# A change to a kernel

A Trainium2 kernel in raw Bass. Each change is traced through the code before it is run; then its result is given, and at the end why.

## The inputs

From the reference program:

~~~python
D_MODEL = 1024
BATCH = 1
SEQ = 1024
DEPTH = 1
DEC_BATCH = 1
DEC_SEQ = 32
PAST_LEN = 512
CHUNK = 64
N_META = 16
D_RG = 1024
N_RG_HEADS = 16
RG_HEAD_DIM = D_RG // N_RG_HEADS
RG_CONV = 4
RG_C = 8.0
D_CV = 1024
CV_CONV = 31
D_MIX = D_RG + D_CV
D_IN = 2 * D_RG + 3 * D_CV
EPS = 1e-6
kernel_name = 'hymba_rglru_conformer_stream_step'
_drawn_inputs = setup_inputs
def setup_inputs(seed: int = 0) -> dict:
    key = jax.random.key(seed)
    ks = jax.random.split(key, 24)
    f32 = jnp.float32
    nrm = lambda k, s, sc: jax.random.normal(k, s, f32) * sc
    u = jax.random.uniform(ks[12], (DEPTH, D_RG), f32, 0.9, 0.999)
    a0 = u ** (1.0 / RG_C)
    lam = jnp.log(a0) - jnp.log1p(-a0)
    return {
        'x_prompt': nrm(ks[0], (BATCH, SEQ, D_MODEL), 1.0),
        'x_sample': nrm(ks[1], (DEC_BATCH, DEC_SEQ, D_MODEL), 1.0),
        'state_rg_h': nrm(ks[2], (DEPTH, DEC_BATCH, D_RG), 0.5),
        'state_rg_conv': nrm(ks[3], (DEPTH, DEC_BATCH, RG_CONV - 1, D_RG), 1.0),
        'state_cv_conv': nrm(ks[4], (DEPTH, DEC_BATCH, CV_CONV - 1, D_CV), 0.5),
        'meta_tokens': nrm(ks[5], (N_META, D_MODEL), 1.0),
        'pre_norm_g': 1.0 + nrm(ks[6], (DEPTH, D_MODEL), 0.02),
        'w_in': nrm(ks[7], (DEPTH, D_MODEL, D_IN), D_MODEL ** -0.5),
        'rg_conv_w': nrm(ks[8], (DEPTH, RG_CONV, D_RG), RG_CONV ** -0.5),
        'rg_conv_b': nrm(ks[9], (DEPTH, D_RG), 0.02),
        'rg_wa': nrm(ks[10], (DEPTH, N_RG_HEADS, RG_HEAD_DIM, RG_HEAD_DIM), RG_HEAD_DIM ** -0.5),
        'rg_ba': nrm(ks[11], (DEPTH, D_RG), 0.02),
        'rg_wx': nrm(ks[13], (DEPTH, N_RG_HEADS, RG_HEAD_DIM, RG_HEAD_DIM), RG_HEAD_DIM ** -0.5),
        'rg_bx': nrm(ks[14], (DEPTH, D_RG), 0.02),
        'rg_lambda': lam,
        'cv_conv_w': nrm(ks[15], (DEPTH, CV_CONV, D_CV), CV_CONV ** -0.5),
        'cv_conv_b': nrm(ks[16], (DEPTH, D_CV), 0.02),
        'cv_ln_g': 1.0 + nrm(ks[17], (DEPTH, D_CV), 0.02),
        'cv_ln_b': nrm(ks[18], (DEPTH, D_CV), 0.02),
        'cv_w_pw2': nrm(ks[19], (DEPTH, D_CV, D_CV), D_CV ** -0.5),
        'cv_b_pw2': nrm(ks[20], (DEPTH, D_CV), 0.02),
        'w_out': nrm(ks[21], (DEPTH, D_MIX, D_MODEL), D_MIX ** -0.5),
        'post_norm_g': 1.0 + nrm(ks[22], (DEPTH, D_MODEL), 0.02),
    }
def setup_inputs(seed=0):
    import zlib
    import numpy as np
    out = dict(_drawn_inputs(seed))
    spreads = {}
    factors = {'rg_ba': 8.0,
     'rg_bx': 8.0,
     'cv_conv_b': 2.737,
     'cv_ln_g': 4.788,
     'cv_ln_b': 5.623,
     'cv_b_pw2': 3.459,
     'post_norm_g': 3.99}
    for name, (base, spread) in spreads.items():
        noise = np.random.default_rng([zlib.crc32(name.encode()), seed]).standard_normal(out[name].shape)
        drawn = base * np.exp(spread * noise) if base else spread * noise
        out[name] = __import__('jax').numpy.asarray(drawn.astype(out[name].dtype))
    for name, factor in factors.items():
        out[name] = (out[name] * factor).astype(out[name].dtype)
    return out
~~~

## The kernel

This version passes the check below. Parts that the changes do not touch are left out, as marked.

~~~python
from contextlib import ExitStack
import numpy as np
import concourse.bass as bass
from concourse import mybir
from concourse.alu_op_type import AluOpType as ALU
F32 = mybir.dt.float32
F32R = mybir.dt.float32r
ACT = mybir.ActivationFunctionType
P = 128
D = 1024
KT = D // P
META, SEQ, DEC = 16, 1024, 32
T = META + SEQ + DEC
TO = SEQ + DEC
EPS = 1e-6
XCH = [(0, 358), (358, 358), (716, 356)]
OCH = 352
assert sum(n for _, n in XCH) == T and 3 * OCH == TO
RW = 4
RPAD = RW - 1
R_SAMPLE_IN = RPAD + META + SEQ + RPAD
R_LEN = 1080
R_CH = R_LEN // 3
# ... lines 24 to 26 left out
CW = 31
CPAD = CW - 1
V_SAMPLE_IN = CPAD + META + SEQ + CPAD
V_IN = V_SAMPLE_IN + DEC
C_LEN = SEQ + CPAD + DEC
C_SAMPLE = SEQ + CPAD
C_CH = C_LEN // 3
# ... lines 34 to 37 left out
Q_CW, Q_BA, Q_BX, Q_SP, Q_NSP = PAR, PAR + CW, PAR + CW + 1, PAR + CW + 2, PAR + CW + 3
PARQ = Q_NSP + 1
O_HP, O_HS, O_RP, O_RS, O_CP, O_CS = 0, 1, 2, 5, 8, 38
NOUT = O_CS + CPAD
# ... lines 42 to 44 left out
ORDER = {s: i for i, s in enumerate(SECTIONS)}
# ... lines 46 to 48 left out
X_BANK = [0, 2, 6]
LAST_GR_BANK = [7, 0, 3]
PW_BANK = [4, 0]
# ... lines 52 to 58 left out
YCH = [(0, 384), (384, 384), (768, 288)]
def build(nc, x_prompt, x_sample, state_rg_h, state_rg_conv, state_cv_conv, meta_tokens, pre_norm_g,
          w_in, rg_conv_w, rg_conv_b, rg_wa, rg_ba, rg_wx, rg_bx, rg_lambda, cv_conv_w, cv_conv_b,
# ... lines 62 to 64 left out
    def take(nbytes):
        at = top[0]
        top[0] = at + (nbytes + 31) // 32 * 32
        assert top[0] <= nc.sbuf_usable_end, (top[0], nc.sbuf_usable_end)
        return at
    def at(name, shape, dt, offset):
        return nc.alloc_sbuf_tensor_at(name, [P] + shape, dt, offset=offset)
    def new(name, shape, dt=F32):
        return at(name, shape, dt, take(4 * int(np.prod(shape))))
    act_hi_at = top[0]
    act_hi = new("act_hi", [KT, T], F32R)
    act_lo = new("act_lo", [KT, T], F32R)
    conv_at = take(4 * KT * C_LEN)
    conv_out = at("conv_out", [KT, C_LEN], F32, conv_at)
    yc_lo = at("yc_lo", [KT, C_LEN], F32R, conv_at)
    wstage_at = take(2 * 4 * D)
    wstage = at("wstage", [2, KT, P], F32, wstage_at)
    w_hi = new("w_hi", [2, KT, P], F32R)
    w_lo = new("w_lo", [2, KT, P], F32R)
    w2_at = take(2 * 4 * D)
    w2_hi = at("w2_hi", [KT, P], F32R, w2_at)
    w2_lo = at("w2_lo", [KT, P], F32R, w2_at + 4 * D)
# ... lines 87 to 90 left out
    WHI = [w_hi[:, 0], w_hi[:, 1], w2_hi[:, :, :]]
    WLO = [w_lo[:, 0], w_lo[:, 1], w2_lo[:, :, :]]
    arena = top[0]
    def phase(start):
        spot = [start]
        def put(name, shape, dt=F32):
            o = spot[0]
            spot[0] = (o + 4 * int(np.prod(shape)) + 31) // 32 * 32
            assert spot[0] <= nc.sbuf_usable_end, (name, spot[0], nc.sbuf_usable_end)
            return at(name, shape, dt, o)
# ... lines 101 to 112 left out
    rg_xl = at("rg_xl", [R_LEN], F32R, arena + 2 * 4 * R_LEN)
# ... lines 114 to 116 left out
    y_rg = put("y_rg", [TO])
    silu_gc = put("silu_gc", [TO])
    gate_w = put("gate_w", [2, KT, 64])
# ... lines 120 to 133 left out
    par_rows = at("par_rows", [D], F32, arena)
    put2, spot2 = phase(cv_bufs)
    sqs = put2("sqs", [4, C_LEN])
    rstd_at = spot2[0]
    rstd_b = put2("rstd_b", [C_LEN])
    silu_l = at("silu_l", [2, TO], F32, cv_bufs)
    state_rows = at("state_rows", [D], F32, rstd_at)
    assert arena + 4 * KT * TO <= cv_bufs
    yr = at("yr", [KT, TO], F32, arena)
    yr_lo = at("yr_lo", [KT, TO], F32R, arena)
    put3, _ = phase(arena + 4 * KT * TO)
    o_tok = put3("o_tok", [9, D])
    rs_o = put3("rs_o", [2, 9])
    put4, spot = phase(w2_at)
# ... lines 148 to 153 stand in the diff
    silu_spill = nc.dram_tensor("silu_spill", [KT, P, TO], F32, kind="Internal").ap()
    yr_spill = nc.dram_tensor("yr_spill", [KT, P, TO], F32, kind="Internal").ap()
    ctx = ExitStack()
    with ctx:
        def sem(name):
            return ctx.enter_context(nc.semaphore(name))
        x_loaded = [sem(f"x_loaded{i}") for i in range(4)]
        g_loaded = sem("g_loaded")
        par_loaded = sem("par_loaded")
        gatew_loaded = sem("gatew_loaded")
        consts = sem("consts")
        x_ss = sem("x_ss")
        x_rt = sem("x_rt")
# ... lines 167 to 179 left out
        w_los = sem("w_los")
# ... lines 181 to 225 left out
        var_done = sem("var_done")
        ln_rstd = sem("ln_rstd")
        z_done = sem("z_done")
        ln_silu = sem("ln_silu")
        v_hi = sem("v_hi")
        v_hi_dve = sem("v_hi_dve")
        v_lo = [sem("v_lo0"), sem("v_lo1")]
        st_turned = sem("st_turned")
        st_rows = sem("st_rows")
        st_out = sem("st_out")
        silu_loaded = [sem("silu_loaded0"), sem("silu_loaded1")]
        pw = sem("pw")
# ... lines 238 to 243 stand in the diff
        o_copied = sem("o_copied")
        o_sq = sem("o_sq")
        o_ssq = sem("o_ssq")
        ss_done = sem("ss_done")
        o_turned = sem("o_turned")
        o_placed = sem("o_placed")
        ss_root = sem("ss_root")
        ss_rs = sem("ss_rs")
        o_scaled = sem("o_scaled")
        y_ready = [sem("y_ready_dve"), sem("y_ready_pool")]
        xr_loaded = [sem(f"xr_loaded{j}") for j in range(3)]
        y_stored = sem("y_stored")
# ... lines 256 to 266 left out
        NX = len(x_tiles)
# ... lines 268 to 273 left out
        par_src = [(P_CW, cv_conv_w[0]), (P_RW, rg_conv_w[0]), (P_RB, rg_conv_b), (P_BA, rg_ba),
# ... lines 275 to 284 left out
        def _(sp):
            def load_x(t):
                for row, src, r0, n in x_tiles[t]:
                    if t >= 4:
                        sp.wait_ge(x_normed, t - 3)
                    sp.dma_start(x_in[row:row + n, t % 4, :], src[r0:r0 + n, :]).then_inc(x_loaded[t % 4], 16)
            def load_w(slot, src):
                sp.dma_start(wstage[:, slot], src).then_inc(w_loaded[slot], 16)
# ... lines 293 to 302 left out
            for t in range(4, NX):
                load_x(t)
            sp.wait_ge(w_los, 1)
            load_w(0, w_in_cols("x", 0))
            sp.wait_ge(w_los, 2)
            load_w(1, w_in_cols("v", 1))
            sp.wait_ge(w_los, 3)
            load_w(0, w_in_cols("g", 1))
            def loop_loads(c, fst, last):
                sp.wait_ge(w_los, c * NS + 4)
                after_reg_wait()
                load_w(0, w_in_cols("gr", c))
                sp.wait_ge(w_los, c * NS + 5)
                after_reg_wait()
                load_w(1, w_in_cols("gc", c))
                sp.wait_ge(w_los, c * NS + 6)
                after_reg_wait()
                load_w(1, w_in_cols("gr", KT - 1) if last else w_in_cols("v", c + 2))
                sp.wait_ge(w_los, c * NS + 7)
                after_reg_wait()
                load_w(0, w_in_cols("x", c + 1))
                sp.wait_ge(w_los, c * NS + 8)
# ... lines 325 to 337 left out
            sp.wait_ge(w_los, N_IN - 1)
            load_w(0, w_pw_v[:, :, 0:P])
            sp.wait_ge(w_los, N_IN)
# ... lines 341 to 353 left out
            with sp.Fori(0, 2) as p:
                for h in range(2):
                    sp.wait_ge(yc, p * 2 + h + 1)
# ... lines 357 to 367 left out
            for h in range(2):
                sp.wait_ge(yc, 4 + h + 1)
# ... lines 370 to 379 left out
            for n in range(2):
                c0, rows = flat[n]
                sp.dma_start(x_res0[0:rows, n], xp_v[c0:c0 + rows, :]).then_inc(xr_loaded[0], 16)
            sp.wait_ge(half_done, KT)
            for n in range(2, 9):
                c0, rows = flat[n]
                src, r0 = (xp_v, c0) if c0 < SEQ else (xs_v, 0)
                sp.dma_start(x_res2[0:rows, n - 2], src[r0:r0 + rows, :]).then_inc(xr_loaded[n // 3], 16)
            for n, (c0, rows) in enumerate(flat):
                dst, r0 = (y_prompt[0], c0) if c0 < SEQ else (y_sample[0], 0)
                if n % 3 < 2:
                    sp.wait_ge(y_ready[0], n // 3 * 2 + n % 3 + 1)
                else:
                    sp.wait_ge(y_ready[1], n // 3 + 1)
                sp.dma_start(dst[r0:r0 + rows, :], o_tok[0:rows, n]).then_inc(y_stored, 16)
            sp.wait_ge(y_stored, 16 * len(flat))
        @block.gpsimd
        def _(pool):
            pool.memset(ident[:, :], 0.0).then_inc(consts, 1)
            pool.memset(mean_w[:, :], 1.0 / D).then_inc(consts, 1)
            pool.memset(eps_col[:, :], EPS).then_inc(consts, 1)
            pool.memset(gate_h[:, :, :].bitcast(F32), 0.0).then_inc(consts, 1)
            pool.memset(gate_l[:, :, :].bitcast(F32), 0.0).then_inc(consts, 1)
# ... lines 403 to 415 stand in the diff
            def w_lo_part(slot, stage, n):
                pool.wait_ge(w_his, n)
                TT(WLO[slot], wstage[:, stage], WHI[slot], ALU.subtract).then_inc(w_los, 1)
            def add_one(d):
                pool.wait_ge(g_read, 2 * d + 2)
                take_wait()
                pool.tensor_scalar(tanh_g[:, :], tanh_g[:, :], 1.0, None, ALU.add).then_inc(one_added, 1)
            def conv_input(d, b):
                pool.wait_ge(v_copied, 3 * d + 3)
                pool.wait_ge(one_added, d + 1)
                for lo, hi, src in ((CPAD, CPAD + META + SEQ, tanh_g[:, 0:META + SEQ]),
                                    (V_SAMPLE_IN, V_IN, tanh_g[:, META + SEQ:T])):
                    TT(cv_in[:, b, lo:hi], src, cv_in[:, b, lo:hi], ALU.mult).then_inc(glu_done, 1)
            def rg_low(c):
# ... lines 430 to 432 left out
                TT(rg_xl[:, :], rg_x[:, :], rg_xh[:, :], ALU.subtract).then_inc(rgxl, 1)
            def y_part(c, gr_reads):
                pool.wait_ge(h_done, 2 * c + 2)
                pool.wait_ge(gr_read, gr_reads)
                TT(y_rg[:, 0:SEQ], rb[:, META:META + SEQ], y_rg[:, 0:SEQ], ALU.mult).then_inc(y_done, 1)
                TT(y_rg[:, SEQ:TO], rb[:, R_SAMPLE:R_SAMPLE + DEC], y_rg[:, SEQ:TO], ALU.mult)\
                    .then_inc(y_done, 1)
            def tile(c, b, fst, second):
# ... lines 441 to 443 left out
                w_lo_part(1, 0, c * NS + 7)
                w_lo_part(2, 0, c * NS + 8)
                rg_low(c)
                if not fst:
                    y_part(c - 1, c)
                w_lo_part(0, 0, c * NS + 9)
                w_lo_part(1, 1, c * NS + 10)
                if not fst:
                    pool.wait_ge(conv_done, c + 1)
                    if second:
                        TT(csum[:, :], conv_out[:, 0, :], conv_out[:, 1, :], ALU.add).then_inc(csummed, 1)
                    else:
                        pool.wait_ge(csummed, c - 1)
# ... lines 457 to 463 stand in the diff
            pool.memset(rg_in[:, 0:RPAD], 0.0).then_inc(pads, 1)
            pool.memset(rg_in[:, R_SAMPLE_IN + DEC:R_IN + 1], 0.0).then_inc(pads, 1)
            pool.memset(cv_in[:, :, 0:CPAD], 0.0).then_inc(pads, 1)
            pool.wait_ge(pads, 3)
            add_one(0)
            w_lo_part(0, 0, 4)
            conv_input(0, 0)
            w_lo_part(1, 1, 5)
            tile(0, 0, True, False)
            tile(1, 1, False, True)
            tile(2, 0, False, False)
            with pool.Fori(1, KT // 2 - 1) as i:
                tile(i * 2 + 1, 1, False, False)
# ... lines 477 to 480 left out
            for i, k in enumerate(LO_POOL):
                hi_done(pool, k)
                TT(act_lo[:, k, 0:SEQ], conv_out[:, k, 0:SEQ], act_hi[:, k, 0:SEQ],
                   ALU.subtract).then_inc(v_lo[0], 1)
                TT(act_lo[:, k, SEQ:TO], conv_out[:, k, C_SAMPLE:C_LEN], act_hi[:, k, SEQ:TO],
                   ALU.subtract).then_inc(v_lo[0], 1)
            y_part(KT - 1, KT - 1 + 3)
            pool.wait_ge(st_rows, 2)
            for dst, row, n in ((rg_h_p[0], O_HP, 1), (rg_h_s[0], O_HS, 1), (rg_c_p[0, 0], O_RP, RPAD),
                                (rg_c_s[0, 0], O_RS, RPAD), (cv_c_p[0, 0], O_CP, CPAD),
                                (cv_c_s[0, 0], O_CS, CPAD)):
                pool.dma_start(dst, state_rows[row:row + n, :]).then_inc(st_out, 16)
            pool.wait_ge(st_out, 16 * 6)
            for j in range(3):
                n, rows = 3 * j + 2, out_tiles[j][2][1]
                pool.wait_ge(xr_loaded[j], 16 * 3)
                pool.wait_ge(o_scaled, j + 1)
                TT(o_tok[0:rows, n], o_tok[0:rows, n], x_res2[0:rows, n - 2], ALU.add).then_inc(y_ready[1], 1)
        @block.tensor
        def _(pe):
            def product(out, wh, wl, xh, xl, start, stop):
# ... lines 502 to 514 stand in the diff
                pe.wait_ge(x_normed, t + 1)
                if t >= 3:
                    pe.wait_ge(x_lo, t - 2)
                for k in range(KT):
                    mm = pe.transpose(ps[:, X_BANK[t % 3] + k // 4, k % 4 * P:k % 4 * P + rows],
                                      x_norm[0:rows, t % 2, k * P:(k + 1) * P], ident[0:rows, 0:rows])
                mm.then_inc(x_turned, 1)
            def gate_chunk(j, banks=(GATE_R_BANK, GATE_I_BANK)):
                for m, bank in enumerate(banks):
                    mm = product(ps[:, bank, 0:R_CH], gate_h[:, m], gate_l[:, m],
                                 rg_xh[:, j * R_CH:(j + 1) * R_CH], rg_xl[:, j * R_CH:(j + 1) * R_CH],
                                 True, True)
                    mm.then_inc(gates, 1)
            def tile(c, fst):
                d = c + 1
                pe.wait_ge(w_los, c * NS + 4)
# ... lines 531 to 534 left out
                for j in range(3):
                    if j == 1 and not fst:
                        pe.wait_ge(gates_read, 6 * c)
                    chunk("g", j)
                pe.wait_ge(w_los, c * NS + 5)
# ... lines 540 to 543 left out
                for j in range(3):
                    chunk("v", j)
                pe.wait_ge(g_read, 2 * d + 2)
                for j in range(3):
                    if j == 2:
                        pe.wait_ge(v_copied, 3 * d + 3)
                    chunk("x", j)
                pe.wait_ge(w_los, c * NS + 6)
                for j in range(3):
                    if j == 2:
                        pe.wait_ge(x_read, 3 * c + 1)
                    chunk("gc", j)
                pe.wait_ge(w_los, c * NS + 7)
                chunk("gr", 0)
                chunk("gr", 1)
                pe.wait_ge(x_read, 3 * c + 3)
                pe.wait_ge(rgxl, c + 1)
                pe.wait_ge(gwl, 2 * c + 2)
                gate_chunk(0)
                chunk("gr", 2)
                pe.wait_ge(gates_read, 6 * c + 2)
                gate_chunk(1)
# ... lines 566 to 577 stand in the diff
                                  par_rows[0:PAR, k * P:(k + 1) * P], ident[0:PAR, 0:PAR])
            mm.then_inc(par_turned, 1)
            pe.wait_ge(w_los, 2)
            for j in range(3):
                chunk("v", j)
            pe.wait_ge(par_ready, 1)
            tile(0, True)
            with pe.Fori(1, KT - 1) as c:
                tile(c, False)
            c = KT - 1
            pe.wait_ge(w_los, c * NS + 3)
            pe.wait_ge(gates_read, 6 * c - 2)
            for j in (1, 2, 0):
                if j == 0:
                    pe.wait_ge(gates_read, 6 * c)
                chunk("x", j)
            pe.wait_ge(w_los, N_IN - 1)
            pe.wait_ge(x_read, 3 * c + 1)
            for j in range(3):
                chunk("gc", j)
            pe.wait_ge(gr_read, c)
            pe.wait_ge(csummed, KT - 1)
            for j in range(3):
                mm = pe.matmul(ps[:, 1 + j, 0:C_CH], mean_w[:, :], csum[:, j * C_CH:(j + 1) * C_CH],
                               start=True, stop=True)
            mm.then_inc(mean_done, 1)
            pe.wait_ge(w_los, N_IN)
            pe.wait_ge(x_read, 3 * c + 3)
            chunk("gr", 0, LAST_GR_BANK[0])
            chunk("gr", 1, LAST_GR_BANK[1])
            pe.wait_ge(gc_read, KT)
            for k in SQ_TILES:
# ... lines 610 to 613 left out
                for j in range(3):
                    mm = pe.matmul(ps[:, 4 + j, 0:C_CH], mean_w[:, :], sqs[:, k % 4, j * C_CH:(j + 1) * C_CH],
                                   start=(k == 0), stop=(k == SQ_TILES[-1]))
                mm.then_inc(sq_used, 1)
            pe.wait_ge(centred, KT)
            chunk("gr", 2, LAST_GR_BANK[2])
# ... lines 620 to 623 left out
            def pw_pair(p, fst):
                for h in range(2):
# ... lines 626 to 630 left out
                    else:
                        pe.wait_ge(yc, p * 2 + h - 1)
                    for k in range(KT):
# ... lines 634 to 638 left out
                        for j in range(3):
                            mm = product(ps[:, PW_BANK[h] + j, 0:OCH], WHI[h][:, k], WLO[h][:, k],
                                         act_hi[:, k, j * OCH:(j + 1) * OCH],
                                         act_lo[:, k, j * OCH:(j + 1) * OCH], k == 0, k == KT - 1)
                    mm.then_inc(pw, 1)
                    if fst:
                        pe.wait_ge(gr_read, KT - 1 + 3)
                        pe.wait_ge(gates_read, 6 * KT - 4 + 2 * h)
                        gate_chunk(1 + h, (7, 3))
            pw_pair(0, True)
            with pe.Fori(1, KT // 2) as p:
                pw_pair(p, False)
            pe.wait_ge(gates_read, 6 * KT)
            pe.wait_ge(cv_saved, 2 * KT)
            pe.wait_ge(rg_saved, 2 * KT)
            pe.wait_ge(h_saved, 2 * KT)
            for k in range(KT):
                mm = pe.transpose(ps[0:NOUT, 3 + 4 * (k // 4), k % 4 * P:(k % 4 + 1) * P],
# ... lines 657 to 667 stand in the diff
                    pe.wait_ge(o_placed, e * 3 + j - 2)
                for i, (c0, rows) in enumerate(out_tiles[j]):
                    mm = pe.transpose(ps[0:rows, 4 + j, i * P:(i + 1) * P],
                                      o_c[:, j % 2, i * P:i * P + rows], ident[:, :])
                mm.then_inc(o_turned, 1)
            def token_sums(j):
                pe.wait_ge(o_ssq, 3 * (KT - 1) + j + 1)
                if j > 0:
                    pe.wait_ge(ss_root, 3 * j)
                for i, (c0, rows) in enumerate(out_tiles[j]):
                    mm = pe.matmul(ps[0:rows, 7, i:i + 1], ssq[:, c0:c0 + rows], mean_w[:, 0:1],
                                   start=(i == 0), stop=True, skip_group_check=True)
                mm.then_inc(ss_done, 1)
            def o_tile(e, first, last):
                for h in range(2):
                    pe.wait_ge(late_los, e * 2 + N_OUT - N_IN + 1 + h)
                    for j in range(3):
                        if h == 0:
                            pe.wait_ge(o_sq, e * 3 - 2 + j)
                        for k in range(KT):
                            mm = o_steps(h, k, j, h == 0 and k == 0, h == 1 and k == KT - 1)
                            if h == 1 and j > 0 and k == 2:
                                turn_out(e, j - 1, False)
                            if h == 1 and j > 0 and k == 3 and last:
                                token_sums(j - 1)
                        if h == 0 and j == 2:
                            mm.then_inc(half_done, 1)
                        if h == 0 and j == 0:
                            turn_out(e - 1, 2, first)
                        if h == 1:
                            mm.then_inc(oproj, 1)
            pe.wait_ge(yc, KT)
            for h in range(2):
                pe.wait_ge(late_los, N_OUT - N_IN + 1 + h)
# ... lines 702 to 708 stand in the diff
                    mm.then_inc(half_done, 1)
# ... lines 710 to 715 stand in the diff
            o_tile(KT - 1, False, True)
            turn_out(KT - 1, 2, False)
            token_sums(2)
        @block.scalar
        def _(act):
            A = act.activation
            def take_wait():
                act.sem_inc(act_steps, 1)
            def w_hi_part(slot, stage):
                A(WHI[slot], wstage[:, stage], ACT.Copy).then_inc(w_his, 1)
            act.preload_act_table(ACT.Sqrt)
            act.wait_ge(consts, 6)
            def x_stats(t):
                rows = x_rows[t]
# ... lines 730 to 732 left out
                A(sq_junk[0:rows, :], x_in[0:rows, t % 4, :], ACT.Square,
                  accum_out=sums[0:rows, t:t + 1]).then_inc(x_ss, 1)
                act.wait_ge(x_ss, t + 1)
                A(sums[0:rows, t:t + 1], sums[0:rows, t:t + 1], ACT.Sqrt, scale=1.0 / D,
                  bias=eps_col[0:rows, :]).then_inc(x_rt, 1)
            def x_hi_part(t):
                rows = x_rows[t]
                b = X_BANK[t % 3]
                act.wait_ge(x_turned, t + 1)
                A(act_hi[:, :, t * P:t * P + rows].rearrange("p (b k) t -> p b k t", b=2),
                  ps[:, b:b + 2, :].rearrange("p b (k t) -> p b k t", t=P)[:, :, :, 0:rows],
                  ACT.Copy).then_inc(x_hi, 1)
            for t in range(NX + 2):
                if t < NX:
# ... lines 747 to 757 left out
            A(par[:, :, 0:PAR].rearrange("p (b k) n -> p b k n", b=2),
              ps[:, 3:8:4, :].rearrange("p b (k n) -> p b k n", n=P)[:, :, :, 0:PAR],
              ACT.Copy).then_inc(par_ready, 1)
# ... lines 761 to 771 left out
            def cv_setup(d, b, reuse):
# ... lines 773 to 776 left out
                A(par_cv[:, b:b + 1, :], par[:, bass.ds(d, 1), :], ACT.Copy).then_inc(par_cv_set, 1)
                A(cv_in[:, b:b + 1, CPAD + META + SEQ:V_SAMPLE_IN],
                  par[:, bass.ds(d, 1), P_CS:P_CS + CPAD], ACT.Copy, scale=2.0).then_inc(cv_state_set, 1)
            def copy_v(d, b):
                act.wait_ge(proj, 6 if isinstance(d, int) and d == 0 else d * (3 * NS) - 3)
                A(cv_in[:, b, CPAD:CPAD + 716].rearrange("p (j n) -> p j n", j=2), ps[:, 0:2, 0:358],
                  ACT.Copy).then_inc(v_copied, 1)
                A(cv_in[:, b, CPAD + 716:CPAD + META + SEQ], ps[:, 2, 0:324], ACT.Copy).then_inc(v_copied, 1)
                A(cv_in[:, b, V_SAMPLE_IN:V_IN], ps[:, 2, 324:356], ACT.Copy).then_inc(v_copied, 1)
            def rg_setup(c, b, fst, reuse):
# ... lines 787 to 789 left out
                A(par_rg[:, b:b + 1, :], par[:, bass.ds(c, 1), :], ACT.Copy).then_inc(par_rg_set, 1)
# ... lines 791 to 793 left out
                for i in range(2):
                    r = slice(64 * i, 64 * i + 64)
                    act.wait_ge(gatew_loaded, 64)
                    A(gate_h[r, :, 64 * i:64 * i + 64], gate_w[r, :, bass.ds(c, 1), :], ACT.Copy)\
# ... lines 798 to 801 left out
                A(rg_in[:, RPAD + META + SEQ:R_SAMPLE_IN], par_rg[:, b, P_RS:P_RS + RPAD], ACT.Copy)\
# ... lines 803 to 806 left out
            def rg_input(c, b, n, fst):
                act.wait_ge(proj, n + (3 if isinstance(c, int) and c == KT - 1 else 2))
                A(rg_in[:, RPAD:RPAD + 716].rearrange("p (j n) -> p j n", j=2), ps[:, 6:8, 0:358],
                  ACT.Copy).then_inc(x_read, 1)
                act.wait_ge(proj, n + 3)
                A(rg_in[:, RPAD + 716:RPAD + META + SEQ], ps[:, 0, 0:324], ACT.Copy).then_inc(x_read, 1)
                A(rg_in[:, R_SAMPLE_IN:R_SAMPLE_IN + DEC], ps[:, 0, 324:356], ACT.Copy).then_inc(x_read, 1)
# ... lines 814 to 819 left out
            def rg_high(c):
                act.wait_ge(rtaps, 3 * c + 3)
                A(rg_xh[:, :], rg_x[:, :], ACT.Copy).then_inc(rgxh, 1)
# ... lines 823 to 828 left out
            def gates_chunk(c, b, j, banks=(GATE_R_BANK, GATE_I_BANK)):
                cols = slice(j * R_CH, (j + 1) * R_CH)
                for m, (bank, dst, bias) in enumerate(zip(banks, (ra, rd), (Q_BA, Q_BX))):
                    act.wait_ge(gates, 6 * c + 2 * j + m + 1)
                    A(dst[:, cols], ps[:, bank, 0:R_CH], ACT.Tanh, scale=0.5,
# ... lines 834 to 906 left out
            for k in range(KT):
# ... lines 908 to 910 left out
                A(sqs[:, k % 4, :], conv_out[:, k, :], ACT.Square).then_inc(squared, 1)
# ... lines 912 to 919 left out
            for step, k in (("silu", 0), ("silu", 1), ("hi", 0), ("silu", 2), ("hi", 1), ("silu", 3),
                            ("hi", 2), ("silu", 4), ("silu", 5), ("hi", 4), ("silu", 6), ("hi", 5),
                            ("silu", 7), ("hi", 7)):
                if step == "silu":
                    act.wait_ge(z_done, k + 1)
                    A(conv_out[:, k, :], conv_out[:, k, :], ACT.Silu, scale=par[:, k, P_LG:P_LG + 1],
                      bias=par[:, k, P_LB:P_LB + 1]).then_inc(ln_silu, 1)
                else:
                    act.wait_ge(ln_silu, k + 1)
                    act.wait_ge(proj, 3 * N_IN)
                    A(act_hi[:, k, 0:SEQ], conv_out[:, k, 0:SEQ], ACT.Copy).then_inc(v_hi, 1)
                    A(act_hi[:, k, SEQ:TO], conv_out[:, k, C_SAMPLE:C_LEN], ACT.Copy).then_inc(v_hi, 1)
# ... lines 932 to 940 left out
                for h in range(2):
                    act.wait_ge(pw, p * 2 + h + 1)
                    act.wait_ge(w_loaded[h], p * 16 + 16 * ((3 if h == 0 else 2) * KT + 2))
                    w_hi_part(h, h)
                    if isinstance(p, int):
                        gates_chunk(c, 1, 1 + h, (7, 3))
                if isinstance(p, int):
                    decay(c, 1, False)
                    root(c)
            pw_weights(0)
            with act.Fori(1, KT // 2) as p:
                pw_weights(p)
            act.wait_ge(st_turned, 1)
# ... lines 954 to 963 stand in the diff
            def o_chunk(e, j, fst, tokens=0):
                c0, n = YCH[j]
                act.wait_ge(oproj, e * 3 + j + 1)
                act.wait_ge(par_ready, 1)
                A(o_t[:, bass.ds(e, 1), c0:c0 + n], ps[:, j, 0:n], ACT.Copy,
                  scale=par[:, bass.ds(e, 1), P_PG:P_PG + 1].rearrange("p a n -> p (a n)"))\
                    .then_inc(o_copied, 1)
                if not (fst and j == 0):
                    act.wait_ge(o_ssq, e * 3 + j)
                if tokens:
                    act.wait_ge(ss_root, tokens)
                A(ps[:, 3, 0:n], ps[:, j, 0:n], ACT.Square).then_inc(o_sq, 1)
            n_loads = [3 * KT + 1 + KT // 2, 2 * KT + 1 + KT // 2]
            def o_chunk(e, j, fst):
                c0, n = YCH[j]
# ... lines 979 to 982 left out
                A(o_c[:, j % 2:j % 2 + 1, 0:n], ps[:, j:j + 1, 0:n], ACT.Copy,
# ... lines 984 to 1006 left out
            def roots(j):
                act.wait_ge(ss_done, j + 1)
                for i, (c0, rows) in enumerate(out_tiles[j]):
                    n = 3 * j + i
                    A(rs_o[0:rows, 0, n:n + 1], ps[0:rows, 7, i:i + 1], ACT.Sqrt,
                      bias=eps_col[0:rows, :]).then_inc(ss_root, 1)
            def scaled(j):
                n, rows = 3 * j + 2, out_tiles[j][2][1]
                act.wait_ge(o_placed, 3 * e + j + 1)
                act.wait_ge(ss_rs, n + 1)
                A(o_tok[0:rows, n], o_tok[0:rows, n], ACT.Copy, scale=rs_o[0:rows, 1, n:n + 1])\
# ... lines 1018 to 1028 left out
        def _(dve):
            STT, TT, TS = dve.scalar_tensor_tensor, dve.tensor_tensor, dve.tensor_scalar
            def w_lo_part(slot, stage, hi_count):
                dve.wait_ge(w_his, hi_count)
                TT(WLO[slot], wstage[:, stage], WHI[slot], ALU.subtract).then_inc(late_los, 1)
            def x_norm_part(t):
                rows = x_rows[t]
                dve.wait_ge(x_rt, t + 1)
                dve.reciprocal(sums[0:rows, t:t + 1], sums[0:rows, t:t + 1]).then_inc(x_rs, 1)
# ... lines 1038 to 1042 left out
                STT(out=x_norm[0:rows, t % 2, :], in0=x_in[0:rows, t % 4, :], scalar=sums[0:rows, t:t + 1],
                    in1=g_bcast[0:rows, :], op0=ALU.mult, op1=ALU.mult).then_inc(x_normed, 1)
            def x_lo_part(t):
                rows = x_rows[t]
                b = X_BANK[t % 3]
                dve.wait_ge(x_hi, t + 1)
                src = ps[:, b:b + 2, :].rearrange("p b (k t) -> p (b k) t", t=P)[:, :, 0:rows]
                TT(act_lo[:, :, t * P:t * P + rows], src, act_hi[:, :, t * P:t * P + rows],
                   ALU.subtract).then_inc(x_lo, 1)
            for t in range(NX + 2):
                if t < NX:
# ... lines 1054 to 1066 left out
            TT(z, lam, neg, ALU.max).then_inc(der, 1)
# ... lines 1068 to 1071 left out
            chain(TT(s, s2, z, ALU.mult))
            chain(TT(s2, s, s, ALU.mult))
# ... lines 1074 to 1079 left out
            chain(TT(poly, poly, neg, ALU.add))
            chain(TS(par[:, :, Q_SP], poly, 8.0, None, ALU.mult))
            TS(par[:, :, Q_NSP], poly, -8.0, None, ALU.mult).then_inc(der, 1)
            TS(par[:, :, Q_CW:Q_CW + CW], par[:, :, P_CW:P_CW + CW], 0.5, None, ALU.mult).then_inc(der, 1)
# ... lines 1084 to 1087 left out
            def tap(d, b, k):
                src, w = cv_in[:, b, META + k:META + k + C_LEN], par_cv[:, b, Q_CW + k:Q_CW + k + 1]
                if k > 0:
                    dve.wait_ge(taps, d * CPAD + k)
                if k == 0:
                    TS(acc[:, :], src, w, par_cv[:, b, P_CB:P_CB + 1], ALU.mult, ALU.add).then_inc(taps, 1)
                elif k < CPAD:
                    STT(out=acc[:, :], in0=src, scalar=w, in1=acc[:, :], op0=ALU.mult,
                        op1=ALU.add).then_inc(taps, 1)
                else:
                    STT(out=conv_out[:, bass.ds(d, 1), :].rearrange("p a n -> p (a n)"), in0=src, scalar=w,
                        in1=acc[:, :], op0=ALU.mult, op1=ALU.add).then_inc(conv_done, 1)
            def some_taps(d, b, first, end):
                for k in range(first, end):
                    tap(d, b, k)
            def conv_start(d, b, fst):
# ... lines 1104 to 1108 left out
                some_taps(d, b, 0, 2)
# ... lines 1110 to 1112 left out
                tap(d, b, 2)
            def gate_low(c):
                for i in range(2):
                    r = slice(64 * i, 64 * i + 64)
                    dve.wait_ge(gwh, 2 * c + i + 1)
                    TT(gate_l[r, :, 64 * i:64 * i + 64],
                       gate_w[r, :, bass.ds(c, 1), :].rearrange("p m a j -> p m (a j)"),
                       gate_h[r, :, 64 * i:64 * i + 64], ALU.subtract).then_inc(gwl, 1)
            def rtap(c, b, k):
                if k == 1:
                    dve.wait_ge(rtap0, c + 1)
                else:
                    dve.wait_ge(rtaps, 3 * c + k - 1)
                STT(out=rg_x[:, :], in0=rg_in[:, k:k + R_LEN], scalar=par_rg[:, b, P_RW + k:P_RW + k + 1],
                    in1=rg_x[:, :], op0=ALU.mult, op1=ALU.add).then_inc(rtaps, 1)
            def b_part(c):
                dve.wait_ge(root_done, c + 1)
                TT(rc[:, :], rc[:, :], rd[:, :], ALU.mult).then_inc(b_done, 1)
            def scan(c, b):
                dve.wait_ge(b_done, c + 1)
                dve.tensor_tensor_scan(rb[:, 0:META + SEQ], ra[:, 0:META + SEQ], rc[:, 0:META + SEQ], 0.0,
                                       ALU.mult, ALU.add).then_inc(h_done, 1)
                dve.tensor_tensor_scan(rb[:, R_SAMPLE:R_SAMPLE + DEC], ra[:, R_SAMPLE:R_SAMPLE + DEC],
                                       rc[:, R_SAMPLE:R_SAMPLE + DEC], par_rg[:, b, P_H0:P_H0 + 1],
                                       ALU.mult, ALU.add).then_inc(h_done, 1)
# ... lines 1138 to 1146 left out
                                    rg_in[:, i:i + RPAD].rearrange("p (a n) -> p a n", a=1)).then_inc(rg_saved, 1)
            def ix_part(c):
                dve.wait_ge(gates_read, 6 * c + 6)
                STT(out=rd[:, :], in0=rd[:, :], scalar=1.0, in1=rg_x[:, :], op0=ALU.add,
                    op1=ALU.mult).then_inc(ix_done, 1)
            def q_part(c):
                dve.wait_ge(a2_done, c + 1)
                dve.wait_ge(ix_done, c + 1)
                STT(out=rc[:, :], in0=rc[:, :], scalar=1.0, in1=rb[:, :], op0=ALU.add,
                    op1=ALU.mult).then_inc(q_done, 1)
            def tile(c, b, fst, at):
                d, o = c + 1, 1 - b
                conv_start(d, o, False)
# ... lines 1160 to 1174 stand in the diff
                    if k == 28:
# ... lines 1176 to 1186 stand in the diff
            with dve.Fori(1, KT // 2 - 1) as i:
                tile(i * 2 + 1, 1, False, 8)
                tile(i * 2 + 2, 0, False, 8)
            c = KT - 1
            dve.wait_ge(cv_saved, 2 * KT)
            dve.wait_ge(conv_done, KT)
            dve.wait_ge(csummed, KT - 2)
            TT(csum[:, :], csum[:, :], conv_out[:, c, :], ALU.add).then_inc(csummed, 1)
            gate_low(c)
            for k in range(1, RW):
                rtap(c, 1, k)
            save_rg(c)
            dve.wait_ge(mean_done, 1)
            for k in range(KT):
                t = conv_out[:, k, :].rearrange("p (j n) -> p j n", j=3)
                TT(t, t, ps[:, 1:4, 0:C_CH], ALU.subtract).then_inc(centred, 1)
            for k in (4, 6):
                dve.wait_ge(squared, k + 2)
                TT(sqs[:, k % 4, :], sqs[:, k % 4, :], sqs[:, k % 4 + 1, :], ALU.add).then_inc(sq_paired, 1)
            w_lo_part(0, 0, N_PW + 1)
            b_part(c - 1)
            scan(c - 1, 0)
            save_h(c - 1)
            dve.wait_ge(ln_rstd, 2)
            for step, k in (("z", 0), ("z", 1), ("z", 2), ("z", 3), ("lo", 0), ("z", 4), ("z", 5),
                            ("lo", 2), ("hi", 3), ("lo", 3), ("z", 6), ("z", 7), ("hi", 6), ("lo", 5),
                            ("lo", 7)):
                if step == "z":
                    TT(conv_out[:, k, :], conv_out[:, k, :], rstd_b[:, :], ALU.mult).then_inc(z_done, 1)
                elif step == "hi":
                    dve.wait_ge(ln_silu, k + 1)
                    dve.wait_ge(proj, 3 * N_IN)
                    dve.tensor_copy(act_hi[:, k, 0:SEQ], conv_out[:, k, 0:SEQ]).then_inc(v_hi_dve, 1)
                    dve.tensor_copy(act_hi[:, k, SEQ:TO], conv_out[:, k, C_SAMPLE:C_LEN]).then_inc(v_hi_dve, 1)
                else:
                    hi_done(dve, k)
                    TT(act_lo[:, k, 0:SEQ], conv_out[:, k, 0:SEQ], act_hi[:, k, 0:SEQ],
                       ALU.subtract).then_inc(v_lo[1], 1)
                    TT(act_lo[:, k, SEQ:TO], conv_out[:, k, C_SAMPLE:C_LEN], act_hi[:, k, SEQ:TO],
                       ALU.subtract).then_inc(v_lo[1], 1)
            w_lo_part(1, 1, N_PW + 2)
            def pw_out(p):
                for h in range(2):
                    k = p * 2 + h
                    dve.wait_ge(pw, k + 1)
                    dve.wait_ge(silu_loaded[h], p * 16 + 16)
                    STT(out=conv_out[:, bass.ds(k, 1), 0:TO].rearrange("p a (j n) -> p (a j) n", j=3),
                        in0=ps[:, PW_BANK[h]:PW_BANK[h] + 3, 0:OCH], scalar=par[:, bass.ds(k, 1), P_B2:P_B2 + 1].rearrange("p a n -> p (a n)"),
                        in1=silu_l[:, h].rearrange("p (j n) -> p j n", j=3), op0=ALU.add,
                        op1=ALU.mult).then_inc(yc, 1)
                    w_lo_part(h, h, p * 2 + N_PW + 3 + h)
            pw_out(0)
            ix_part(c)
            q_part(c)
            b_part(c)
            scan(c, 1)
            save_h(c)
            with dve.Fori(1, KT // 2) as p:
# ... lines 1245 to 1251 stand in the diff
            def place(e, j):
                dve.wait_ge(o_turned, e * 3 + j + 1)
                n = len(out_tiles[j])
                if j == 2:
                    n -= 1
                    dve.tensor_copy(o_tok[0:DEC, 8:9, bass.ds(e * P, P)],
                                    ps[0:DEC, 6:7, n * P:(n + 1) * P])
                dve.tensor_copy(o_tok[:, 3 * j:3 * j + n, bass.ds(e * P, P)],
                                ps[:, 4 + j, 0:n * P].rearrange("p (a n) -> p a n", n=P)).then_inc(o_placed, 1)
            def add_squares(e, j, fst):
                c0, n = YCH[j]
                dve.wait_ge(o_sq, e * 3 + j + 1)
                if fst:
                    dve.tensor_copy(ssq[:, c0:c0 + n], ps[:, 3, 0:n]).then_inc(o_ssq, 1)
                else:
                    dve.wait_ge(o_ssq, e * 3 + j - 2)
                    TT(ssq[:, c0:c0 + n], ssq[:, c0:c0 + n], ps[:, 3, 0:n], ALU.add).then_inc(o_ssq, 1)
# ... lines 1269 to 1285 left out
            def rstd(j):
                for i, (c0, rows) in enumerate(out_tiles[j]):
                    n = 3 * j + i
                    dve.wait_ge(ss_root, n + 1)
                    dve.reciprocal(rs_o[0:rows, 1, n:n + 1], rs_o[0:rows, 0, n:n + 1]).then_inc(ss_rs, 1)
# ... lines 1291 to 1313 left out
_INS = ["x_prompt", "x_sample", "state_rg_h", "state_rg_conv", "state_cv_conv", "meta_tokens", "pre_norm_g",
        "w_in", "rg_conv_w", "rg_conv_b", "rg_wa", "rg_ba", "rg_wx", "rg_bx", "rg_lambda", "cv_conv_w",
# ... lines 1316 to 1318 left out
def kernel(**inputs):
# ... lines 1320 to 1323 left out
    for name in _INS:
        a = np.ascontiguousarray(inputs[name])
        arrays[f"in_{name}"] = a
        args.append(nc.dram_tensor(f"in_{name}", a.shape, mybir.dt.from_np(a.dtype), kind="ExternalInput").ap())
    for i, shape in enumerate(_OUTS):
        args.append(nc.dram_tensor(f"out_{i}", shape, F32, kind="ExternalOutput").ap())
# ... lines 1330 to 1332 left out
~~~

## The check

Each version is built for the chip and then run in the instruction-level simulator with its race detector on. The run must end, and the outputs must be finite and agree with the reference within bounds. A version can fail by a data race, a semaphore race, a deadlock, NaN or inf, wrong values, a read of memory that it has not written, or a refusal by the build. The simulator fills memory that was never written with NaN and refuses most reads of bytes that still belong to an earlier tile.

## Change 1, to the kernel above

~~~diff
--- before.py
+++ after.py
@@ -148,6 +148,7 @@
     o_c = put4("o_c", [2, YCH[0][1]])
     ssq = put4("ssq", [TO])
     assert spot[0] <= w2_at + 2 * 4 * D
+    y0_hi = at("y0_hi", [TO], F32R, w2_at)
     x_res0 = at("x_res0", [2, D], F32, wstage_at)
     x_res2 = at("x_res2", [7, D], F32, act_hi_at)
     ps = nc.alloc_psum_tensor("ps", [P, 8, 512], F32)
@@ -238,6 +239,7 @@
         yc = sem("yc")
         yr_in = sem("yr_in")
         yh = sem("yh")
+        y0_placed = sem("y0_placed")
         yl = sem("yl")
         oproj = sem("oproj")
         half_done = sem("half_done")
@@ -403,13 +405,6 @@
             pool.wait_ge(consts, 5)
             pool.affine_select(out=ident[:, :], in_=ident[:, :], compare_op=ALU.not_equal, fill=1.0,
                                base=0, pattern=[[-1, P]], channel_multiplier=1).then_inc(consts, 1)
-            for row, src in par_src:
-                n = src.shape[0]
-                pool.dma_start(par_rows[row:row + n, :], src).then_inc(par_loaded, 16)
-            for m, w in enumerate((rg_wa, rg_wx)):
-                for b in range(2):
-                    pool.dma_start(gate_w[64 * b:64 * b + 64, m],
-                                   w[0].rearrange("(c b) i j -> b i c j", b=2)[b]).then_inc(gatew_loaded, 16)
             TT = pool.tensor_tensor
             def take_wait():
                 pool.sem_inc(pool_steps, 1)
@@ -457,7 +452,16 @@
                         take_wait()
                         TT(csum[:, :].rearrange("p (a n) -> p a n", a=1), csum[:, :].rearrange("p (a n) -> p a n", a=1),
                            conv_out[:, bass.ds(c, 1), :], ALU.add).then_inc(csummed, 1)
+            def load_par(rows):
+                for row, src in rows:
+                    pool.dma_start(par_rows[row:row + src.shape[0], :], src).then_inc(par_loaded, 16)
+            load_par(par_src[:7])
             w_lo_part(0, 0, 1)
+            load_par(par_src[7:])
+            for m, w in enumerate((rg_wa, rg_wx)):
+                for b in range(2):
+                    pool.dma_start(gate_w[64 * b:64 * b + 64, m],
+                                   w[0].rearrange("(c b) i j -> b i c j", b=2)[b]).then_inc(gatew_loaded, 16)
             w_lo_part(1, 1, 2)
             w_lo_part(2, 0, 3)
             pool.wait_ge(par_turned, 1)
@@ -502,13 +506,15 @@
                 pe.matmul(out, wh, xh, start=start, stop=False)
                 pe.matmul(out, wh, xl, start=False, stop=False)
                 return pe.matmul(out, wl, xh, start=False, stop=stop)
-            def chunk(s, j, bank=None):
+            def chunk(s, j, bank=None, between={}):
                 bank = (BANK[s] + j) % 8 if bank is None else bank
                 c0, n = (META + j * OCH, OCH) if s in ("gr", "gc") else XCH[j]
                 w = WSLOT[s]
                 for k in range(KT):
                     mm = product(ps[:, bank, 0:n], WHI[w][:, k], WLO[w][:, k],
                                  act_hi[:, k, c0:c0 + n], act_lo[:, k, c0:c0 + n], k == 0, k == KT - 1)
+                    if k in between:
+                        turn_x(between[k])
                 mm.then_inc(proj, 1)
             def turn_x(t):
                 rows = x_rows[t]
@@ -566,12 +572,12 @@
                 pe.wait_ge(gc_read, c + 1)
                 gate_chunk(2, (5, 6))
             pe.wait_ge(consts, 6)
-            for j, (t0, t1) in enumerate(((0, 5), (5, 8), (8, NX))):
-                for t in range(t0, t1):
-                    turn_x(t)
-                pe.wait_ge(w_los, 1)
+            for t in range(5):
+                turn_x(t)
+            pe.wait_ge(w_los, 1)
+            for j, between in enumerate(({1: 5, 3: 6, 6: 7}, {2: 8}, {})):
                 pe.wait_ge(x_lo, 3 * j + 3)
-                chunk("g", j)
+                chunk("g", j, between=between)
             pe.wait_ge(par_loaded, 16 * len(par_src))
             for k in range(KT):
                 mm = pe.transpose(ps[:, 3 + 4 * (k // 4), k % 4 * P:k % 4 * P + PAR],
@@ -657,11 +663,12 @@
                                   states[:, k, :], ident[:, :])
             mm.then_inc(st_turned, 1)
             halves = [(act_hi, yc_lo), (act_lo, yr_lo)]
-            def o_steps(h, k, j, start, stop):
+            def o_steps(h, k, j, start, stop, aside=False):
                 hi, lo = halves[h]
                 c0, n = YCH[j]
                 return product(ps[:, j, 0:n], WHI[h][:, k], WLO[h][:, k],
-                               hi[:, k, c0:c0 + n], lo[:, k, c0:c0 + n], start, stop)
+                               y0_hi[:, c0:c0 + n] if aside else hi[:, k, c0:c0 + n],
+                               lo[:, k, c0:c0 + n], start, stop)
             def turn_out(e, j, fst):
                 pe.wait_ge(o_copied, e * 3 + j + 1)
                 if not fst:
@@ -702,7 +709,8 @@
                 for k in range(KT):
                     pe.wait_ge(yl, h * KT + k + 1)
                     for j in range(3):
-                        mm = o_steps(h, k, j, h == 0 and k == 0, h == 1 and k == KT - 1)
+                        mm = o_steps(h, k, j, h == 0 and k == 0, h == 1 and k == KT - 1,
+                                     aside=(h == 0 and k == 0))
                         if h == 1 and k == KT - 1:
                             mm.then_inc(oproj, 1)
                 if h == 0:
@@ -710,6 +718,7 @@
             pe.wait_ge(st_rows, 2)
             for j in range(2):
                 turn_out(0, j, True)
+            pe.wait_ge(y0_placed, 1)
             o_tile(1, True, False)
             with pe.Fori(2, KT - 1) as e:
                 o_tile(e, False, False)
@@ -954,10 +963,14 @@
             for i in range(2):
                 A(state_rows[0:NOUT, i * 512:(i + 1) * 512], ps[0:NOUT, 3 + 4 * i, :], ACT.Copy)\
                     .then_inc(st_rows, 1)
+            act.wait_ge(yc, 1)
+            A(y0_hi[:, :], conv_out[:, 0, 0:TO], ACT.Copy).then_inc(yh, 1)
             act.wait_ge(pw, KT)
-            for k in range(KT):
+            for k in range(1, KT):
                 act.wait_ge(yc, k + 1)
                 A(act_hi[:, k, 0:TO], conv_out[:, k, 0:TO], ACT.Copy).then_inc(yh, 1)
+            act.wait_ge(yh, 1)
+            A(act_hi[:, 0, 0:TO], y0_hi[:, :].bitcast(F32), ACT.Copy).then_inc(y0_placed, 1)
             act.wait_ge(yr_in, 16)
             for k in range(KT):
                 A(act_lo[:, k, 0:TO], yr[:, k, :], ACT.Copy).then_inc(yh, 1)
@@ -1160,15 +1173,16 @@
                 gate_low(c)
                 tap(d, o, 3)
                 for k in range(4, CW):
+                    if not fst and k == at + 1:
+                        b_part(c - 1)
+                    if not fst and k == at + 2:
+                        scan(c - 1, 1 - b)
                     if not fst and k == at + 3:
-                        b_part(c - 1)
-                    if not fst and k == at + 4:
-                        scan(c - 1, 1 - b)
-                    if not fst and k == at + 5:
                         save_h(c - 1)
-                    if not fst and at <= k < at + 3:
-                        rtap(c, b, k - at + 1)
-                    if k == at + 3:
+                    if k == at:
+                        if not fst:
+                            for r in range(1, RW):
+                                rtap(c, b, r)
                         save_rg(c)
                     if k == 26:
                         ix_part(c)
@@ -1176,11 +1190,10 @@
                         q_part(c)
                     tap(d, o, k)
             conv_start(0, 0, True)
-            some_taps(0, 0, 3, 22)
+            some_taps(0, 0, 3, 23)
             for k in range(1, RW):
                 rtap(0, 0, k)
-                tap(0, 0, 21 + k)
-            some_taps(0, 0, 25, CW)
+            some_taps(0, 0, 23, CW)
             tile(0, 0, True, 4)
             tile(1, 1, False, 4)
             tile(2, 0, False, 6)
@@ -1245,7 +1258,8 @@
                 pw_out(p)
             for k in range(KT):
                 dve.wait_ge(yh, k + 1)
-                TT(yc_lo[:, k, 0:TO], conv_out[:, k, 0:TO], act_hi[:, k, 0:TO], ALU.subtract).then_inc(yl, 1)
+                TT(yc_lo[:, k, 0:TO], conv_out[:, k, 0:TO], y0_hi[:, :] if k == 0 else act_hi[:, k, 0:TO],
+                   ALU.subtract).then_inc(yl, 1)
             for k in range(KT):
                 dve.wait_ge(yh, KT + k + 1)
                 TT(yr_lo[:, k, :], yr[:, k, :], act_lo[:, k, 0:TO], ALU.subtract).then_inc(yl, 1)
~~~

### Trace

1. The hunks.
- H1: new `y0_hi` [TO] F32R at `w2_at`.
- H2: new semaphore `y0_placed`.
- H3/H4: the Pool DMAs for `par_rows` and `gate_w` move below: seven before `w_lo_part(0, 0, 1)`, the rest and the four gate loads after it.
- H5/H6: `chunk` gains `between`; `turn_x(5..8)` now sit inside the "g" chunks.
- H7/H8: the first output tile reads `y0_hi` for h=0, k=0.
- H9: PE waits `y0_placed` before `o_tile(1, ...)`.
- H10: ACT writes `y0_hi` after `yc>=1`, later copies it into `act_hi[:, 0]`.
- H11/H12: DVE `rtap`, `b_part`, `scan`, `save_h`, `save_rg` reordered among the taps.
- H13: DVE `yc_lo[:, 0]` reads `y0_hi`.

2. H1, bytes. `y0_hi` is 1056 × 4 = 4224 bytes from `w2_at`, inside the 8192 taken. It covers all of `w2_hi` (4096 bytes) and 128 bytes of `w2_lo`. `put4` starts at the same place: `o_c` is [2, 384] × 4 = 3072 bytes, so bytes 0–3071; `ssq` is 4224 bytes, so 3072–7295. `y0_hi` thus overlaps slot 2 weights, all of `o_c`, and `ssq` columns 0–287 (1152 bytes). No space is added.

3. Is the write of `y0_hi` ordered after the last readers of `WHI[2]`/`WLO[2]`? ACT first waits `st_turned>=1`, incremented by PE's last state transpose, after every `chunk` and `pw_pair`. The Trainium skill, "TensorE: Matmul & The Clock Gate", states that matmuls start and end in program order. Pool's reads of `WHI[2]` precede `w_los`, which PE waited on. That wait closes it. The Copy from F32 into F32R has the form of `w_hi_part`.

4. Readers of `y0_hi` against the writers of `o_c` and `ssq`.
- PE reads it in the first output tile at h=0, k=0, after `yl>=1`, which follows `yh>=1`. `oproj` is incremented at h=1, k=7, later in PE order. `o_c` is written after `oproj` (the wait of the second `o_chunk`, lines 979–982, is left out; it reads `ps[:, j]`, which needs `oproj`).
- DVE reads it in `yl` number 1; PE waits `yl` up to 16 before `oproj`. `ssq` is written after `o_sq`, which follows `oproj`.
- ACT reads it in the `y0_placed` copy. Is that read finished before `o_c` is written? The next ACT work is `A(act_lo[:, k], yr...)`, giving `yh` 9..16, then `yl` 9..16, then `oproj`. These increments come from later ACT instructions; the Trainium skill, "PSUM — Partial Sum Buffer", calls the ScalarE queue strict FIFO with updates firing on completion. The chain orders the read before both `o_c` and `ssq` writes, provided a later completion on ACT covers the earlier read. The read itself is guarded by `act.wait_ge(yh, 1)`.

5. `yh` counts. ACT: `y0_hi` gives 1, k=1..7 give 2..8, the placing copy increments `y0_placed` only, `act_lo` copies give 9..16. DVE waits `yh>=k+1` (k=0: 1, k=3: 4, k=7: 8) and `KT+k+1` (9..16). All increments come from ACT, so the values match.

6. The write to `act_hi[:, 0]`. The pointwise matmuls read it until `pw=8`; `act.wait_ge(pw, KT)` precedes. In the first output tile `aside` covers all three j at h=0, k=0, so nothing reads `act_hi[:, 0]` there; h=1 reads `act_lo`. `o_tile(1)` reads it after `pe.wait_ge(y0_placed, 1)`. `x_res2` (7 × 4096 = 28672 bytes over `act_hi`) is loaded after `half_done>=8`, past that wait. `bitcast(F32)` of F32R data copies already-rounded values, which round to themselves; `gate_h.bitcast(F32)` shows the call exists. DVE's `yc_lo[:, 0]` overwrites `conv_out[:, 0]` after `yh>=1`, its last ACT read.

7. H6, PE order: turn 0–4; chunk g0 with turns 5, 6, 7; g1 with turn 8; g2. Nine tiles: 8 × 128 + 48 = 1072. Each `turn_x(t)` waits `x_normed>=t+1` and `x_lo>=t-2`. Cycle? The DVE/ACT loop over `range(NX + 2)` needs only earlier `x_turned`; turns keep order 0..8. g0 needs columns 0–357, `x_lo>=3`; g1 to 715, `x_lo>=6`; g2 to 1071, `x_lo>=9`, after turn 8 inside g1. Newly, turns 5–7 follow `w_los>=1` as before (old code waited it after turn 4 too). No new cycle.

8. Banks during the interleave. A transpose with `first_mm` clears the written-bits of its bank, so it must not hit the open group. `X_BANK` = [0, 2, 6]: t=5 banks 6,7; t=6 banks 0,1; t=7 banks 2,3; t=8 banks 6,7. `BANK` is left out. From printed reads: v is 0,1,2 (`copy_v`), x is 6,7,0 (`rg_input`). In the old order turns 5–7 ran after g0 was complete and before its result was read by the loop's end, covering banks 0–3, 6, 7; so g0 sits in 4 or 5. Turn 8 followed g1, which excludes 6, 7; with g1 = g0+1, g0=4, g1=5, g2=6. g0 open on bank 4, g1 on bank 5: no turn touches them. g2 writes bank 6 after `x_lo>=9`, the last read of turn 8. The comment-free `j == 1` wait on `gates_read` fits `gate_chunk(2, (5, 6))`, supporting g1=5.

9. H3/H4. The removed block held no waits. `par_loaded` is waited at the full `16 * len(par_src)`, `gatew_loaded` at 64; partial sums cannot meet these. `par_turned` needs all `par` DMAs; those are issued before Pool's wait on `par_turned`, and the move puts only the `w_his>=1` wait before the last seven of them. ACT's first `w_hi_part` position is left out (747–757), but PE already needed `w_los>=1` before its `par` transposes, so `w_his` 1 cannot depend on them. `par_rows` aliases the arena; `rg_in` memsets stay behind `par_turned`.

10. H11, `at`=4, c=1: k=4 three rtaps then `save_rg(1)`; k=5 `b_part(0)`; k=6 `scan`; k=7 `save_h`. The relative order of rtaps before `b_part` holds as before (old: rtaps at 4,5,6, `b_part` at 7). `save_rg` moves ahead of `b_part`, `scan`. Each `rtap` k=2,3 waits `rtaps>=3c+k-1`, so back-to-back reads of `rg_x` are semaphore-guarded: c=1 waits 4, then 5. `save_rg` follows `rtap(c,·,1)`, whose `rtap0` wait covers `rg_in`; for c=0 the rtaps ran earlier. Do earlier positions form a cycle? `b_part(c-1)` waits `root_done>=c`; the taps it now precedes signal only `taps`, consumed on DVE; `conv_done` comes at k=30 in both orders. Same for c=5,6 with `at`=8. Tap chain waits `taps>=d*30+k` are unchanged.

11. H12: taps 3–22, three rtaps, taps 23–30: all 31 taps once. The first rtap moves from after tap 21 to after tap 22; the other two move earlier, each guarded.

12. Weighing. No certain fault was found. The riskiest access is ACT's read of `y0_hi` against the later `o_c`/`ssq` writes on the same bytes, closed by the chain `yh` 9..16 → `pe.wait_ge(yl, h * KT + k + 1)` → `oproj`; a possible race report there ranks first, the unseen `BANK` second. The forecast is a pass.

Verdict before the run: it passes the check (chance of passing: 75 in 100).

### Result

The version passed the check.

## Why change 1 passed

A near version read memory that it had not written, or went out of bounds:

~~~text
RuntimeError: Attempt to read data for sbuf tensor y0_f_101 (id: 58) accessed memory that's potentially conflicting with
  - y0_hi_100 (line 71, 
~~~

From that version to this one:

~~~diff
--- before.py
+++ after.py
@@ -150,5 +150,4 @@
     assert spot[0] <= w2_at + 2 * 4 * D
     y0_hi = at("y0_hi", [TO], F32R, w2_at)
-    y0_f = at("y0_f", [TO], F32, w2_at)
     x_res0 = at("x_res0", [2, D], F32, wstage_at)
     x_res2 = at("x_res2", [7, D], F32, act_hi_at)
@@ -972,5 +971,5 @@
                 A(act_hi[:, k, 0:TO], conv_out[:, k, 0:TO], ACT.Copy).then_inc(yh, 1)
             act.wait_ge(yh, 1)
-            A(act_hi[:, 0, 0:TO], y0_f[:, :], ACT.Copy).then_inc(y0_placed, 1)
+            A(act_hi[:, 0, 0:TO], y0_hi[:, :].bitcast(F32), ACT.Copy).then_inc(y0_placed, 1)
             act.wait_ge(yr_in, 16)
             for k in range(KT):
~~~

The most exposed place is the new `y0_hi`, 1056 × 4 = 4224 bytes at `w2_at`. Those bytes also carry `w2_hi`, part of `w2_lo`, `o_c` and part of `ssq`. The deciding rule is the check's own, confirmed by the message: most reads are refused when the bytes still belong to another tensor name.

In the passing version the bytes are written as `y0_hi` by `A(y0_hi[:, :], conv_out[:, 0, 0:TO], ACT.Copy)`. All three readers use that name: PE in `o_steps`, DVE in the `yc_lo` subtract, and the placing copy. That copy gets its F32 view through `y0_hi[:, :].bitcast(F32)`, the same tensor under another dtype, after `act.wait_ge(yh, 1)`.

The near version declared a second tensor, `y0_f = at("y0_f", [TO], F32, w2_at)`, and read `y0_f[:, :]` in that copy. The printed lines never write under `y0_f`, so the bytes still belonged to `y0_hi`. The message names that pair: a read of `y0_f_101` conflicting with `y0_hi_100`. The address and the wait are the same in both versions, so on a chip the near version would likely read the same data (not run). The order against later `o_c` and `ssq` writes rests on `yh` 9..16, `yl`, `oproj`; the race detector raised nothing there.

The trace in hindsight. Steps 4 and 6 decided it: every reader of `y0_hi` follows its write, and the placing copy reads through the `bitcast`. Step 6 judged that call only for rounding and existence, not for keeping the written name, which is what the near run isolates. Two side remarks are false, and neither changes the verdict. Step 10 says `save_rg` moves ahead of `scan`, but it already stood there (old: `save_rg` at `at + 3`, `scan` at `at + 4`); it moves ahead of `b_part` only. Step 11 says the other two rtaps move earlier, but the second stays between taps 22 and 23; only the third moves, from after tap 23 to after tap 22. Step 4 rested on left-out waits in the second `o_chunk`; step 8 inferred `BANK`; step 9 rested on the unseen first `w_hi_part`; step 10 on the bodies of `save_rg` and `save_h`. The pass settles, for the simulator only, both doubts of step 12: no race on the `y0_hi` read, and no bank clash in the interleaved turns.

To carry over. When a change adds a buffer over reused SBUF bytes and one reader needs another dtype, check that each reader uses the tensor name that wrote the bytes. A `bitcast` of that tensor keeps the name; a second allocation at the same offset does not.
